# A closing SBUF-to-SBUF transposing DMA on the sync queue between the weight loads and the output stores

A Trainium2 kernel in raw Bass, reviewed for correctness before it was run.

## The reference

~~~python
import jax, jax.numpy as jnp
from jax import lax
import numpy as np
D_MODEL = 1024
BATCH = 1
SEQ = 256
DEPTH = 2
HEAD_DIM = 64
MLA_HEADS = 8
MLA_Q_RANK = 192
MLA_KV_RANK = 128
MLA_NOPE = 64
MLA_ROPE = 32
MLA_V = 64
ROPE_THETA = 10000.0
FOX_HEADS = 8
DSA_HEADS = 8
IDX_HEADS = 8
IDX_DIM = 32
DSA_MAX_TOPK = 256
N_BRANCH = 3
BRANCH_WIDTH = MLA_HEADS * MLA_V
D_FF = 2816
CONV_WIDTH = 3
Q_BLOCK = 128
LN_EPS = 1e-5
RMS_EPS = 1e-6
DEEPNORM_ALPHA = (2 * DEPTH) ** 0.25
DEEPNORM_BETA = (8 * DEPTH) ** -0.25
SPLIT_SIZES = (
    MLA_Q_RANK, MLA_KV_RANK, MLA_ROPE,
    FOX_HEADS * HEAD_DIM, FOX_HEADS * HEAD_DIM, FOX_HEADS * HEAD_DIM, FOX_HEADS,
    DSA_HEADS * HEAD_DIM, HEAD_DIM, HEAD_DIM,
    IDX_HEADS * IDX_DIM, IDX_DIM, IDX_HEADS,
    N_BRANCH * D_MODEL,
)
D_IN = sum(SPLIT_SIZES)
kernel_name = 'hybrid_mla_fox_dsa_deepnorm'
def _layernorm(x, g, b):
    xf = x.astype(jnp.float32)
    mu = jnp.mean(xf, -1, keepdims=True)
    var = jnp.mean(jnp.square(xf - mu), -1, keepdims=True)
    return ((xf - mu) * lax.rsqrt(var + LN_EPS) * g + b).astype(x.dtype)
def _rmsnorm(x, g):
    xf = x.astype(jnp.float32)
    return (xf * lax.rsqrt(jnp.mean(jnp.square(xf), -1, keepdims=True) + RMS_EPS) * g).astype(x.dtype)
def _split_cols(z):
    parts = []
    off = 0
    for width in SPLIT_SIZES:
        parts.append(z[..., off:off + width])
        off += width
    return parts
def _rope(x, pos):
    half = x.shape[-1] // 2
    inv = ROPE_THETA ** (-jnp.arange(half, dtype=jnp.float32) / half)
    ang = pos.astype(jnp.float32)[..., None] * inv
    cos = jnp.cos(ang)[:, :, None, :]
    sin = jnp.sin(ang)[:, :, None, :]
    xf = x.astype(jnp.float32)
    x1, x2 = xf[..., :half], xf[..., half:]
    return jnp.concatenate([x1 * cos - x2 * sin, x1 * sin + x2 * cos], -1).astype(x.dtype)
def _alibi_slopes(n):
    return jnp.exp2(-8.0 * jnp.arange(1, n + 1, dtype=jnp.float32) / n)
def _sweep_blocks(block_fn, seq):
    starts = jnp.arange(seq // Q_BLOCK, dtype=jnp.int32) * Q_BLOCK
    out = lax.map(block_fn, starts)
    nb, b, qb, h, dv = out.shape
    return jnp.transpose(out, (1, 0, 2, 3, 4)).reshape(b, nb * qb, h * dv)
def _dense_causal_attention(q, k, v, scale, log_decay_cum):
    seq = q.shape[1]
    key_pos = jnp.arange(seq, dtype=jnp.int32)
    cum_k = None if log_decay_cum is None else jnp.transpose(log_decay_cum, (0, 2, 1))
    def block(start):
        qb = lax.dynamic_slice_in_dim(q, start, Q_BLOCK, axis=1)
        s = jnp.einsum('bqhd,bkhd->bhqk', qb, k).astype(jnp.float32) * scale
        if cum_k is not None:
            cum_q = lax.dynamic_slice_in_dim(cum_k, start, Q_BLOCK, axis=2)
            s = s + (cum_q[..., :, None] - cum_k[..., None, :])
        q_pos = start + jnp.arange(Q_BLOCK, dtype=jnp.int32)
        s = jnp.where(key_pos[None, :] <= q_pos[:, None], s, -jnp.inf)
        p = jax.nn.softmax(s, axis=-1).astype(v.dtype)
        return jnp.einsum('bhqk,bkhd->bqhd', p, v)
    return _sweep_blocks(block, seq)
def _dsa_attention(q, k_sh, v_sh, iq, ik, iw, positions, slopes, topk):
    seq = q.shape[1]
    key_pos = jnp.arange(seq, dtype=jnp.int32)
    scale = HEAD_DIM ** -0.5
    gather = jax.vmap(lambda table, idx: table[idx])
    def block(start):
        qb = lax.dynamic_slice_in_dim(q, start, Q_BLOCK, axis=1)
        iqb = lax.dynamic_slice_in_dim(iq, start, Q_BLOCK, axis=1)
        iwb = lax.dynamic_slice_in_dim(iw, start, Q_BLOCK, axis=1).astype(jnp.float32)
        pq = lax.dynamic_slice_in_dim(positions, start, Q_BLOCK, axis=1)
        q_pos = start + jnp.arange(Q_BLOCK, dtype=jnp.int32)
        causal = key_pos[None, :] <= q_pos[:, None]
        idx_logit = jnp.einsum('bqhe,bke->bqhk', iqb, ik).astype(jnp.float32)
        score = jnp.einsum('bqhk,bqh->bqk', jax.nn.relu(idx_logit), iwb)
        score = jnp.where(causal[None], score, -jnp.inf)
        _, sel = lax.top_k(score, topk)
        k_sel = gather(k_sh, sel)
        v_sel = gather(v_sh, sel)
        p_sel = gather(positions, sel)
        s = jnp.einsum('bqhd,bqkd->bhqk', qb, k_sel).astype(jnp.float32) * scale
        dist = jnp.abs(pq[:, :, None] - p_sel).astype(jnp.float32)
        s = s - slopes[None, :, None, None] * dist[:, None]
        valid = sel <= q_pos[None, :, None]
        s = jnp.where(valid[:, None], s, -jnp.inf)
        p = jax.nn.softmax(s, axis=-1).astype(v_sh.dtype)
        return jnp.einsum('bhqk,bqkd->bqhd', p, v_sel)
    return _sweep_blocks(block, seq)
def _mixer(x, positions, w_in, b_gate, b_forget, q_norm, kv_norm, w_uq, w_ukv, w_branch, w_out, slopes, topk):
    bsz, seq, _ = x.shape
    z = x @ w_in
    (c_q, c_kv, k_rope, f_q, f_k, f_v, f_logit, s_q, s_k, s_v, i_q, i_k, i_w, gate_logit) = _split_cols(z)
    q = (_rmsnorm(c_q, q_norm) @ w_uq).reshape(bsz, seq, MLA_HEADS, MLA_NOPE + MLA_ROPE)
    kv = (_rmsnorm(c_kv, kv_norm) @ w_ukv).reshape(bsz, seq, MLA_HEADS, MLA_NOPE + MLA_V)
    q = jnp.concatenate([q[..., :MLA_NOPE], _rope(q[..., MLA_NOPE:], positions)], -1)
    k_r = jnp.broadcast_to(_rope(k_rope[:, :, None, :], positions), (bsz, seq, MLA_HEADS, MLA_ROPE))
    k = jnp.concatenate([kv[..., :MLA_NOPE], k_r], -1)
    o_mla = _dense_causal_attention(q, k, kv[..., MLA_NOPE:], (MLA_NOPE + MLA_ROPE) ** -0.5, None)
    log_f = jax.nn.log_sigmoid((f_logit + b_forget).astype(jnp.float32))
    heads = lambda t, h: t.reshape(bsz, seq, h, HEAD_DIM)
    o_fox = _dense_causal_attention(heads(f_q, FOX_HEADS), heads(f_k, FOX_HEADS), heads(f_v, FOX_HEADS),
                                    HEAD_DIM ** -0.5, jnp.cumsum(log_f, axis=1))
    o_dsa = _dsa_attention(heads(s_q, DSA_HEADS), s_k, s_v, i_q.reshape(bsz, seq, IDX_HEADS, IDX_DIM),
                           i_k, i_w, positions, slopes, topk)
    branches = jnp.stack([o_mla, o_fox, o_dsa], axis=2)
    proj = jnp.einsum('bsnc,ncd->bsnd', branches, w_branch)
    gates = jax.nn.sigmoid(gate_logit.reshape(bsz, seq, N_BRANCH, D_MODEL) + b_gate)
    merged = jnp.einsum('bsnd,bsnd->bsd', gates, proj)
    return merged @ w_out
def _conv_glu_ffn(x, w_up, conv_w, conv_b, w_down):
    seq = x.shape[1]
    u = x @ w_up
    gate, val = u[..., :D_FF], u[..., D_FF:]
    gp = jnp.pad(gate, ((0, 0), (CONV_WIDTH - 1, 0), (0, 0)))
    conv = conv_b
    for j in range(CONV_WIDTH):
        conv = conv + gp[:, j:j + seq] * conv_w[j]
    return (jax.nn.gelu(conv, approximate=False) * val) @ w_down
def setup_inputs(seed: int = 0) -> dict:
    key = jax.random.key(seed)
    ks = jax.random.split(key, 20)
    f32 = jnp.float32
    nrm = lambda k, shape, scale: jax.random.normal(k, shape, f32) * scale
    x = nrm(ks[0], (BATCH, SEQ, D_MODEL), 1.0)
    start = jax.random.randint(ks[1], (BATCH, 1), 0, 1024, dtype=jnp.int32)
    positions = start + jnp.arange(SEQ, dtype=jnp.int32)[None, :]
    w_in = nrm(ks[2], (DEPTH, D_MODEL, D_IN), D_MODEL ** -0.5)
    b_gate = nrm(ks[3], (DEPTH, N_BRANCH, D_MODEL), 0.02)
    b_forget = 1.0 + 3.0 * jax.random.uniform(ks[4], (DEPTH, FOX_HEADS), f32)
    mla_q_norm = 1.0 + nrm(ks[5], (DEPTH, MLA_Q_RANK), 0.02)
    mla_kv_norm = 1.0 + nrm(ks[6], (DEPTH, MLA_KV_RANK), 0.02)
    mla_w_uq = nrm(ks[7], (DEPTH, MLA_Q_RANK, MLA_HEADS * (MLA_NOPE + MLA_ROPE)), MLA_Q_RANK ** -0.5)
    mla_w_ukv = nrm(ks[8], (DEPTH, MLA_KV_RANK, MLA_HEADS * (MLA_NOPE + MLA_V)), MLA_KV_RANK ** -0.5)
    w_branch = nrm(ks[9], (DEPTH, N_BRANCH, BRANCH_WIDTH, D_MODEL), DEEPNORM_BETA * BRANCH_WIDTH ** -0.5)
    w_out = nrm(ks[10], (DEPTH, D_MODEL, D_MODEL), DEEPNORM_BETA * D_MODEL ** -0.5)
    ln1_g = 1.0 + nrm(ks[11], (DEPTH, D_MODEL), 0.02)
    ln1_b = nrm(ks[12], (DEPTH, D_MODEL), 0.02)
    ffn_w_up = nrm(ks[13], (DEPTH, D_MODEL, 2 * D_FF), D_MODEL ** -0.5)
    ffn_conv_w = nrm(ks[14], (DEPTH, CONV_WIDTH, D_FF), CONV_WIDTH ** -0.5)
    ffn_conv_b = nrm(ks[15], (DEPTH, D_FF), 0.02)
    ffn_w_down = nrm(ks[16], (DEPTH, D_FF, D_MODEL), DEEPNORM_BETA * D_FF ** -0.5)
    ln2_g = 1.0 + nrm(ks[17], (DEPTH, D_MODEL), 0.02)
    ln2_b = nrm(ks[18], (DEPTH, D_MODEL), 0.02)
    return {'x': x, 'positions': positions, 'w_in': w_in, 'b_gate': b_gate, 'b_forget': b_forget,
            'mla_q_norm': mla_q_norm, 'mla_kv_norm': mla_kv_norm, 'mla_w_uq': mla_w_uq, 'mla_w_ukv': mla_w_ukv,
            'w_branch': w_branch, 'w_out': w_out, 'ln1_g': ln1_g, 'ln1_b': ln1_b,
            'ffn_w_up': ffn_w_up, 'ffn_conv_w': ffn_conv_w, 'ffn_conv_b': ffn_conv_b, 'ffn_w_down': ffn_w_down,
            'ln2_g': ln2_g, 'ln2_b': ln2_b}
def reference(x, positions, w_in, b_gate, b_forget, mla_q_norm, mla_kv_norm, mla_w_uq, mla_w_ukv,
              w_branch, w_out, ln1_g, ln1_b, ffn_w_up, ffn_conv_w, ffn_conv_b, ffn_w_down, ln2_g, ln2_b):
    seq = x.shape[1]
    topk = min(DSA_MAX_TOPK, seq // 4)
    slopes = _alibi_slopes(DSA_HEADS)
    for l in range(DEPTH):
        y = _mixer(x, positions, w_in[l], b_gate[l], b_forget[l], mla_q_norm[l], mla_kv_norm[l],
                   mla_w_uq[l], mla_w_ukv[l], w_branch[l], w_out[l], slopes, topk)
        x = _layernorm(DEEPNORM_ALPHA * x + y, ln1_g[l], ln1_b[l])
        y = _conv_glu_ffn(x, ffn_w_up[l], ffn_conv_w[l], ffn_conv_b[l], ffn_w_down[l])
        x = _layernorm(DEEPNORM_ALPHA * x + y, ln2_g[l], ln2_b[l])
    return x
_drawn_inputs = setup_inputs
def setup_inputs(seed=0):
    import zlib
    import numpy as np
    out = dict(_drawn_inputs(seed))
    spreads = {}
    factors = {'b_gate': 8.0, 'mla_q_norm': 8.0, 'mla_kv_norm': 8.0, 'ffn_conv_b': 8.0}
    for name, (base, spread) in spreads.items():
        noise = np.random.default_rng([zlib.crc32(name.encode()), seed]).standard_normal(out[name].shape)
        drawn = base * np.exp(spread * noise) if base else spread * noise
        out[name] = __import__('jax').numpy.asarray(drawn.astype(out[name].dtype))
    for name, factor in factors.items():
        out[name] = (out[name] * factor).astype(out[name].dtype)
    return out
~~~

## The kernel before

This version passed the check below.

Parts that the change does not touch are left out, as marked.

~~~python
from contextlib import ExitStack
import numpy as np
import concourse.bass as bass
from concourse import mybir
F32 = mybir.dt.float32
F32R = mybir.dt.float32r
BF16 = mybir.dt.bfloat16
I32 = mybir.dt.int32
ACT = mybir.ActivationFunctionType
ALU = mybir.AluOpType
AX = mybir.AxisListType
P = 128
T = 256
NT = T // P
DM = 1024
KD = DM // P
H = 8
NB = 3
HD = 64
ROPE = 32
HALF = ROPE // 2
QK = HD + ROPE
QR = 192
KVR = 128
IH, IDIM = 8, 32
DFF = 2816
FT = DFF // P
TOPK = T // 4
DEPTH = 2
ALPHA = float((2 * DEPTH) ** 0.25)
LN_EPS, RMS_EPS = 1e-5, 1e-6
THETA = 10000.0
WIDTHS = (QR, KVR, ROPE, H * HD, H * HD, H * HD, H, H * HD, HD, HD, IH * IDIM, IDIM, IH, NB * DM)
OFFS = [sum(WIDTHS[:i]) for i in range(len(WIDTHS) + 1)]
(C_CQ, C_CKV, C_KR, C_FQ, C_FK, C_FV, C_FL, C_SQ, C_SK, C_SV, C_IQ, C_IK, C_IW, C_GATE, DIN) = OFFS
TOK_COLS = [(C_CQ, QR + KVR + ROPE), (C_SV, HD), (C_FL, H), (C_IW, IH)]
Z_CQ, Z_CKV, Z_KR = 0, QR, QR + KVR
Z_SV, Z_FL, Z_IW = QR + KVR + ROPE, QR + KVR + ROPE + HD, QR + KVR + ROPE + HD + H
ZW = Z_IW + IH
PANEL = 2048
A_AT, FV_AT, FQ_AT, UQ_AT, FK_AT, KEYS_AT, IQ_AT, UKV_AT, SQ_AT = 0, 2, 4, 6, 7, 9, 10, 11, 12
GATE_AT = 14
BR_AT = GATE_AT + NB * KD // 2
OUT_AT = BR_AT + 2 * NB
UP_AT = OUT_AT + 4
DOWN_AT = UP_AT + FT
DOWN_K = [4, 3, 3, 3, 3, 3, 3]
NP = DOWN_AT + 2 * len(DOWN_K)
NGATED = 4
PADS = (48, 24, 112, 48, 208)
NHI, NLO = 4, 6
EARLY = (A_AT, A_AT + 1)
FIRST_SHIFT = 32
SKEWED = 4
UP_BY_TOKEN = 3
MASKED = 1e30
LOWEST = -3.0e38
TAKEN = -3.3e38
SLOTS = NB * H
PAIRS = SLOTS // 2
FOX, MLA, DSA = 0, 1, 2
W_BRANCH = (1, 0, 2)
LAG_S, LAG_E, LAG_T, LAG_V = 1, 2, 3, 4
LAST_SLOT = 2 * (PAIRS - 1) + LAG_V
B_S, B_PT, B_GATE, B_O, B_QK = (0, 1), (2, 3), (4, 5), 6, 7
B_TOK = ((0, 1), (2, 3))
B_LAT = (4, 5)
B_FEAT = (6, 7)
B_NOPE, B_ROPE = (0, 1), 2
B_VALUES = (2, 3)
B_TURNED_Q, B_TURNED_K = 5, 4
B_CUM = 4
B_INDEX = (0, 1, 2, 3)
B_PROJ = (4, 5, 7)
B_R = ((2, 3), (0, 1))
B_X = ((4, 5), (6, 7))
B_VEC = (4, 3)
B_UP = (6, 7, 4, 5)
B_UP_TOK = (2, 0, 4)
FEATURES = ((FQ_AT, 2), (FQ_AT + 1, 2), (FK_AT, 2), (FK_AT + 1, 2), (KEYS_AT, 1), (IQ_AT, 2), (SQ_AT, 2), (SQ_AT + 1, 2))
FEATURE_NO = {p: sum(n for q, n in FEATURES if q < p) for p, _ in FEATURES}
FEATURE_TILES = sum(n for _, n in FEATURES)
BY_DVE = {FK_AT, FK_AT + 1, KEYS_AT}
PER = dict(
# ... lines 85 to 104 left out
def build_program(nc, x, positions, w_in, b_gate, b_forget, q_norm, kv_norm, w_uq, w_ukv, w_branch, w_out,
                  ln1_g, ln1_b, w_up, conv_w, conv_b, w_down, ln2_g, ln2_b, out):
    ctx = ExitStack()
    with ctx:
        def sb(name, shape, dt=F32):
            return ctx.enter_context(nc.sbuf_tensor(name, shape, dt))
        def sem(name):
            return ctx.enter_context(nc.semaphore(name))
# ... lines 113 to 118 left out
        s_third_lo = sem("third_lo")
        s_x_ready_0 = sem("x_ready_0")
        s_x_ready_1 = sem("x_ready_1")
        s_x_turned = sem("x_turned")
# ... lines 123 to 194 left out
        loaded = [ctx.enter_context(nc.semaphore(f"w_loaded{i}")) for i in range(NLO + len(EARLY))]
        s_in = ctx.enter_context(nc.semaphore("inputs_loaded"))
        s_first_in = ctx.enter_context(nc.semaphore("first_quarter_loaded"))
        s_second_in = ctx.enter_context(nc.semaphore("second_quarter_loaded"))
        s_third_in = ctx.enter_context(nc.semaphore("second_panel_half_loaded"))
        s_x_in = [ctx.enter_context(nc.semaphore(f"x_loaded{n}")) for n in range(2 * NT)]
        s_vecs = ctx.enter_context(nc.semaphore("vectors_loaded"))
        s_gb = ctx.enter_context(nc.semaphore("norm_vectors_loaded"))
        s_keys_copied = ctx.enter_context(nc.semaphore("keys_copied"))
        s_const = ctx.enter_context(nc.semaphore("constants_ready"))
        s_setup = ctx.enter_context(nc.semaphore("setup_steps"))
        s_out = ctx.enter_context(nc.semaphore("outputs_stored"))
        def at(name, l, count):
            return l * PER[name] + count
        def x_order(l, j, t, half):
            return 4 * j + (2 * half + t if (l, j) == (0, 0) else 2 * t + half)
        def normed(l, j, half):
            return 4 * l + 2 * j + half - 1
        def later(l, p, n):
# ... lines 214 to 216 left out
        def turn_of(l, p):
            return l * NP + p - sum((m, q) < (l, p) for m in range(1, DEPTH) for q in EARLY)
        def slot_of(l, p, n):
            return n + p - A_AT if is_early(l, p) else turn_of(l, p) % n
# ... lines 221 to 226 left out
        decay_rows = nc.dram_tensor("decay_rows", [DEPTH, H, T], F32, kind="Internal").ap()
        ps = ctx.enter_context(nc.psum_tensor("ps", [P, 8, 512], F32))
        with ExitStack() as over:
            raw = over.enter_context(nc.sbuf_tensor("raw", [P, NLO, PANEL], F32))
# ... lines 231 to 251 left out
        with ExitStack() as over:
            over.enter_context(nc.sbuf_tensor("beside_early", [P, 48], F32))
            early_hi = over.enter_context(nc.sbuf_tensor("early_hi", [P, 2, 4 * ZW], F32R))
        ot_hi = sb("ot_hi", [P, 8, T], F32R)
        ot_lo = sb("ot_lo", [P, 8, T], F32R)
        V_CW, V_CB, V_BG = 0, 3 * FT, 4 * FT
        V_QN = V_BG + NB * KD
        V_KN = V_QN + 2
        V_END = V_KN + 1
        def sized(stack):
            return lambda name, shape, dt=F32: stack.enter_context(nc.sbuf_tensor(name, shape, dt))
# ... lines 263 to 329 left out
        with ExitStack() as ffn:
# ... lines 331 to 333 left out
            ht_lo = sf("ht_lo", [P, FT, T], F32R)
            cv = sf("cv", [P, 2, T])
            ge = sf("ge", [P, 2, T])
            hf = sf("hf", [P, 2, T])
            u_tok = sf("u_tok", [P, NT, UP_BY_TOKEN, 2 * P])
# ... lines 339 to 347 left out
            with ExitStack() as over:
                early_raw = over.enter_context(nc.sbuf_tensor("early_raw", [P, 2, 4 * ZW], F32))
# ... lines 350 to 360 left out
        SPAN = (slice(0, P), slice(P, 3 * P))
        ROUND = 1.5 * 2 ** 23
        TWO_PI = (6.28125, 0.0019340515136718750, float(np.float32(2 * np.pi - 6.28125 - 0.0019340515136718750)))
        PI_BELOW = 3.1415925
        N_CONST = 3
        PANEL_HALVES = (slice(0, 2 * ZW), slice(2 * ZW, 4 * ZW))
        FIRST_PARTS = [slice(ZW * i, ZW * i + ZW) for i in range(4)]
        N_VECS = 7
        s_pool = ctx.enter_context(nc.semaphore("gpsimd_constants"))
# ... lines 370 to 378 left out
            if is_early(l, p):
                return early_hi[:, p - A_AT, :]
            return w_hi[:, slot_of(l, p, NHI), FIRST_SHIFT if p in EARLY else 0:]
        def turned(i):
            return pts_odd if i % 2 else pts_even
        def two_outputs(g):
            return ((ot_hi[:, 2 * g:2 * g + 2, :], ot_lo[:, 2 * g:2 * g + 2, :]) if g < 4 else
                    (ot_hi_last[:, 2 * g - 8:2 * g - 6, :], ot_lo_last[:, 2 * g - 8:2 * g - 6, :]))
        def outputs(i):
            return (ot_hi[:, i, :], ot_lo[:, i, :]) if i < 8 else (ot_hi_last[:, i - 8, :], ot_lo_last[:, i - 8, :])
        def column(w, c0, f):
            return w[:, c0 + f:c0 + f + 1] if isinstance(f, int) else w[:, bass.ds(f + c0, 1)]
        def tile_at(w, f):
            return w[:, f, :] if isinstance(f, int) else w[:, bass.ds(f, 1), :].rearrange("p a t -> p (a t)")
        def gate_at(u):
            half = gates_early if u < SLOTS // 2 else gates_late
            return half[:, u % (SLOTS // 2), :]
        def split_behind(l, p):
            if l == 0:
                return [p + 2] if p >= 1 else []
            return {0: [], 1: [4], 2: [5], 3: []}.get(p, [p + 2])
        def even_slot_pair(s, lag):
            i, odd = divmod(s - lag, 2)
            return [i] if not odd and 0 <= i < PAIRS else []
        def fourth_slot_pairs(s, lag):
            return [i // 2 for i in even_slot_pair(s, lag) if i % 2]
        def spread_rows(w, a):
            return w[HD * a:HD * a + HD]
        def x_half(t, half):
            k = KD // 2
            return ((slice(None), slice(k * half, k * half + k), slice(P * t, P * t + P)),
                    ps[:, B_X[t][half], :].rearrange("p (k t) -> p k t", t=P))
        def by_head(w, n):
            return w.rearrange("p (h n) -> p h n", n=n)
        def plain_psum(a):
            return ps[HD * a:HD * a + HD, B_NOPE[0]:B_NOPE[1] + 1, :].rearrange("p b (j t) -> p (b j) t", j=2)
        def plain(w, a):
            return w[0:HD, a:H:2, :]
        def proj_psum(u):
            return ps[:, B_PROJ[u % len(B_PROJ)], 0:T]
        def up_tokens_psum(t, f, n):
            if t == 1 and f < 2:
                return ps[:, B_UP_TOK[0], 2 * P * f:2 * P * (f + n)]
            return ps[:, B_UP_TOK[f], 0:2 * P]
        def feature_psum(p, i):
            return ps[:, B_FEAT[(FEATURE_NO[p] + i) % 2], 0:T]
        inv_freq = (np.float32(THETA) ** (-np.arange(HALF, dtype=np.float32) / np.float32(HALF))).astype(np.float32)
        def loads(l, p):
            if (l, p) == (0, A_AT + 1):
                return 1
            if p in (A_AT, A_AT + 1):
                return len(TOK_COLS) + (1 if (l, p) != (0, 0) else 0)
            return {KEYS_AT: 3, UQ_AT: 4}.get(p, 2)
        def loaded_count(l, p):
            return 16 * sum(loads(*divmod(g, NP)) for g in range(l * NP + p + 1)
                            if slot_of(*divmod(g, NP), NLO) == slot_of(l, p, NLO))
        def weight_rows(w, l, r0, nr, c0, ncol):
            return w[bass.ds(l, 1), r0:r0 + nr, c0:c0 + ncol].rearrange("a (k p) n -> p (a k) n", p=P)
        def view(flat, k, ncol, k0=0, nk=None):
            nk = k - k0 if nk is None else nk
            return flat[:, 0:k * ncol].rearrange("p (k n) -> p k n", k=k)[:, k0:k0 + nk, :]
        def halves(l, p):
            s = panel_raw(l, p)
            def cut(w, r0, k, c0, ncol):
                a = k // 2
                return [(view(s, k, ncol, 0, a), weight_rows(w, l, r0, a * P, c0, ncol)),
                        (view(s, k, ncol, a), weight_rows(w, l, r0 + a * P, (k - a) * P, c0, ncol))]
            if p in (A_AT, A_AT + 1):
                r0, panel = 512 * (p - A_AT), view(s, 4, ZW)
                (c, n), *rest = TOK_COLS
                pieces = [(panel[:, 2 * i:2 * i + 2, 0:n], weight_rows(w_in, l, r0 + 256 * i, 256, c, n))
                          for i in range(2)]
                to = n
                for c, n in rest:
                    pieces.append((panel[:, :, to:to + n], weight_rows(w_in, l, r0, 512, c, n)))
                    to += n
                return pieces
            if p in (FV_AT, FV_AT + 1):
                return cut(w_in, 512 * (p - FV_AT), 4, C_FV, 512)
            if p == KEYS_AT:
                panel = view(s, KD, P)
                return [(panel[:, :, to:to + n], weight_rows(w_in, l, 0, DM, c, n))
                        for to, c, n in ((0, C_SK, HD), (HD, C_IK, IDIM), (HD + IDIM, C_IK, IDIM))]
            for at, c in ((FQ_AT, C_FQ), (FK_AT, C_FK), (SQ_AT, C_SQ)):
                if p in (at, at + 1):
                    return cut(w_in, 0, KD, c + T * (p - at), T)
            if p == IQ_AT:
                return cut(w_in, 0, KD, C_IQ, T)
            if p == UQ_AT:
                return [(by_head(s[0:n, c + to:c + to + H * w], w),
                         w_uq[bass.ds(l, 1), r:r + n, :].rearrange("a p (h n) -> (a p) h n", n=QK)[:, :, at:at + w])
                        for n, r, c in ((P, 0, 0), (QR - P, P, H * QK)) for to, at, w in ((0, 0, HD), (H * HD, HD, ROPE))]
            if p == UKV_AT:
                return [(by_head(s[:, 512 * i:512 * i + 512], HD),
                         w_ukv[bass.ds(l, 1), :, :].rearrange("a p (h n) -> (a p) h n", n=2 * HD)[:, :, HD * i:HD * i + HD])
                        for i in (1, 0)]
            if p < BR_AT:
                return cut(w_in, 0, KD, C_GATE + T * (p - GATE_AT), 256)
            if p < OUT_AT:
                n, c = W_BRANCH[(p - BR_AT) // 2], (p - BR_AT) % 2
                wb = w_branch[bass.ds(l, 1), n].rearrange("a k n -> a k n")
                return [(view(s, 4, 512, 2 * i, 2),
                         wb[:, 256 * i:256 * i + 256, 512 * c:512 * c + 512].rearrange("a (k p) n -> p (a k) n", p=P))
                        for i in (1, 0)]
            if p < UP_AT:
                kh, c = divmod(p - OUT_AT, 2)
                return cut(w_out, 512 * kh, 4, 512 * c, 512)
            if p < DOWN_AT:
                return up_halves(l, s, p - UP_AT)
            c, g = divmod(p - DOWN_AT, len(DOWN_K))
            return cut(w_down, P * sum(DOWN_K[:g]), DOWN_K[g], 512 * c, 512)
        def first_panel(half):
            panel, rows, to = view(panel_raw(0, A_AT), 4, ZW), 256 * half, 0
            pieces = []
            for c, n in TOK_COLS:
                pieces.append((panel[:, 2 * half:2 * half + 2, to:to + n], weight_rows(w_in, 0, rows, 256, c, n)))
                to += n
            return pieces
        def up_halves(l, s, f):
            return [(view(s, KD, 2 * P)[:, :, P * i:P * i + P],
                     w_up[bass.ds(l, 1), :, bass.ds(f * P + DFF * i, P)].rearrange("a (k p) n -> p (a k) n", p=P))
                    for i in range(2)]
        def panel_extents(p):
            if p in (A_AT, A_AT + 1):
                return [(P, slice(0, 4 * ZW))]
            if p == KEYS_AT:
                return [(P, slice(0, KD * P))]
            if p == UQ_AT:
                return [(P, slice(0, H * QK)), (QR - P, slice(H * QK, 2 * H * QK))]
            if p == UKV_AT:
                return [(P, slice(0, 1024))]
            if p >= DOWN_AT:
                return [(P, slice(0, 512 * DOWN_K[(p - DOWN_AT) % len(DOWN_K)]))]
            return [(P, slice(0, PANEL))]
        block = ctx.enter_context(nc.Block())
        @block.sync
        def _(sp):
            def load_x(t, half):
                cols = slice(512 * half, 512 * half + 512)
                sp.dma_start(x_tok[:, t, cols], x[0, P * t:P * t + P, cols]).then_inc(s_x_in[2 * half + t], 16)
            load_x(0, 0)
            (dst, src), values_in = first_panel(0)[:2]
            sp.dma_start(dst[:, 0:1, :], src[:, 0:1, :]).then_inc(s_first_in, 16)
            sp.dma_start(*values_in).then_inc(s_first_in, 16)
            sp.dma_start(dst[:, 1:2, :], src[:, 1:2, :]).then_inc(s_second_in, 16)
            for dst, src in first_panel(1)[:2]:
                sp.dma_start(dst, src).then_inc(loaded[slot_of(0, 0, NLO)], 16)
            load_x(1, 0)
            load_x(0, 1)
            load_x(1, 1)
            big, more, values_in = halves(0, 1)[:3]
            sp.dma_start(*big).then_inc(s_third_in, 16)
            sp.dma_start(*values_in).then_inc(s_third_in, 16)
            sp.dma_start(*more).then_inc(loaded[slot_of(0, 1, NLO)], 16)
            for l in range(DEPTH):
                for p in range(NP):
                    if used_before(l, p, NLO):
                        sp.wait_ge(s_panel_used, used_before(l, p, NLO))
                    for dst, src in halves(l, p) if (l, p) not in ((0, 0), (0, 1)) else []:
                        sp.dma_start(dst, src).then_inc(loaded[slot_of(l, p, NLO)], 16)
            for t in range(NT):
                for half in range(2):
                    cols = slice(512 * half, 512 * half + 512)
                    if t == 0:
                        sp.wait_ge(s_x_ready_0, normed(DEPTH, 0, half))
                    else:
                        sp.wait_ge(s_x_ready_1, normed(DEPTH, 0, half))
                    sp.dma_start(out[0, P * t:P * t + P, cols], x_tok[:, t, cols]).then_inc(s_out, 16)
            sp.wait_ge(s_out, 16 * 2 * NT)
        @block.tensor
        def _(pe):
            def product(dst, a_hi, a_lo, b_hi, b_lo, first, last):
                pe.matmul(dst, a_hi, b_hi, start=first, stop=False)
                pe.matmul(dst, a_hi, b_lo, start=False, stop=False)
                return pe.matmul(dst, a_lo, b_hi, start=False, stop=last)
            def panel(l, p, k, ncol):
                pe.wait_ge(s_weights_lo, at("weights_lo", l, p + 1))
                return view(panel_hi(l, p), k, ncol), view(panel_lo(l, p), k, ncol)
            def token_half(l, p, t, k_of, nk, ncol, lhs, dst, first, last):
                whi, wlo = view(panel_hi(l, p), nk, ncol), view(panel_lo(l, p), nk, ncol)
                tok = slice(P * t, P * t + P)
                for k in range(nk):
                    ins = product(dst, lhs[0][:, k_of + k, tok], lhs[1][:, k_of + k, tok], whi[:, k, :], wlo[:, k, :],
                                  first and k == 0, last and k == nk - 1)
                return ins
            def by_token(l, p, k_of, nk, ncol, lhs, banks, first, last):
                pe.wait_ge(s_weights_lo, at("weights_lo", l, p + 1))
                for t in range(NT):
                    yield t, token_half(l, p, t, k_of, nk, ncol, lhs, ps[:, banks[t], 0:ncol], first, last)
            def one_token_first(l, panels, lhs, turn):
                for t in range(NT):
                    for n, (p, c, k_of, nk, first, last) in enumerate(panels):
                        if t == 0:
                            pe.wait_ge(s_weights_lo, at("weights_lo", l, p + 1))
                            if p in (OUT_AT, OUT_AT + 2):
                                pe.wait_ge(s_merged_lo_ready, at("merged_lo_ready", l, 4 + 2 * (p - OUT_AT)))
                        elif n == turn:
                            turn_x(*(later(l, p, NP - p) if p >= DOWN_AT else (l, 1)), 0)
                        ins = token_half(l, p, t, k_of, nk, 512, lhs, ps[:, B_R[c][t], :], first, last)
                        if t == 1:
                            ins.then_inc(s_panel_used, 1)
                        elif last:
                            ins.then_inc(s_residual_product, 1)
            def keep_clock_up(bank, n):
                for _ in range(n):
                    pe.matmul(ps[:, bank, 0:P], ident_b[:], ident_b[:], start=True, stop=True)
            def turn_x(l, j, t, parts=range(2)):
                for half in parts:
                    if l == 0 and j == 0:
                        pe.wait_ge(s_x_in[2 * half + t], 16)
                    elif t == 0:
                        pe.wait_ge(s_x_ready_0, normed(l, j, half))
                    else:
                        pe.wait_ge(s_x_ready_1, normed(l, j, half))
                    for k in range(KD // 2):
                        kk = KD // 2 * half + k
                        ins = pe.transpose(ps[:, B_X[t][half], P * k:P * k + P], x_tok[:, t, P * kk:P * kk + P],
                                           ident[:])
                    ins.then_inc(s_x_turned, 1)
            def turn_vectors(l):
                pe.wait_ge(s_vecs, 16 * N_VECS * (l + 1))
                pe.transpose(ps[:, B_VEC[l], 0:P], vecs[:], ident[:]).then_inc(s_vectors_turned, 1)
            def first_token_panel():
                whi, wlo = view(panel_hi(0, A_AT), 4, ZW), view(panel_lo(0, A_AT), 4, ZW)
                for t in range(NT):
                    pe.wait_ge(s_x_lo_ready, t + 1)
                    for k in range(4):
                        if t == 0 and k == 2:
                            turn_x(0, 0, 1, (0,))
                        if t == 1 and k == 0:
                            turn_x(0, 0, 0, (1,))
                        if t == 1 and k == 2:
                            turn_x(0, 0, 1, (1,))
                        if t == 0 and k < 3:
                            pe.wait_ge(s_first_lo, k + 1)
                        if t == 0 and k == 3:
                            pe.wait_ge(s_weights_lo, 1)
                        tok = slice(P * t, P * t + P)
                        ins = product(ps[:, B_TOK[0][t], 0:ZW], xt_hi[:, k, tok], xt_lo[:, k, tok], whi[:, k, :], wlo[:, k, :],
                                      k == 0, False)
                ins.then_inc(s_panel_used, 1)
            def second_token_panel():
                whi, wlo = view(panel_hi(0, A_AT + 1), 4, ZW), view(panel_lo(0, A_AT + 1), 4, ZW)
                for k in range(4):
                    if k == 0:
                        pe.wait_ge(s_third_lo, 1)
                    if k == 2:
                        pe.wait_ge(s_weights_lo, 2)
                    for t in range(NT):
                        if k == 0:
                            pe.wait_ge(s_x_lo_ready, NT + t + 1)
                        tok = slice(P * t, P * t + P)
                        ins = product(ps[:, B_TOK[0][t], 0:ZW], xt_hi[:, 4 + k, tok], xt_lo[:, 4 + k, tok], whi[:, k, :],
                                      wlo[:, k, :], False, k == 3)
                        if k == 3 and t == 0:
                            ins.then_inc(s_tokens_product, 1)
                ins.then_inc(s_panel_used, 1)
            def token_panel(l, chunk, half):
                if chunk == 0:
                    pe.wait_ge(s_x_lo_ready, at("x_lo_ready", l, 4))
                first, ncol = ((A_AT, ZW), (FV_AT, H * HD))[chunk]
                for t, ins in by_token(l, first + half, 4 * half, 4, ncol, (xt_hi, xt_lo), B_TOK[chunk], half == 0, half == 1):
                    if half == 1 and t == 0:
                        ins.then_inc(s_tokens_product, 1)
                ins.then_inc(s_panel_used, 1)
            def token_panel_half(l, t, chunk, half):
                first, ncol = ((A_AT, ZW), (FV_AT, H * HD))[chunk]
                if t == 0:
                    pe.wait_ge(s_weights_lo, at("weights_lo", l, first + half + 1))
                pe.wait_ge(s_x_lo_ready, at("x_lo_ready", l, 2 * t + half + 1))
                ins = token_half(l, first + half, t, 4 * half, 4, ncol, (xt_hi, xt_lo), ps[:, B_TOK[chunk][t], 0:ncol],
                                 half == 0, half == 1)
                if t == 1:
                    ins.then_inc(s_panel_used, 1)
                elif half == 1:
                    ins.then_inc(s_tokens_product, 1)
            def feature_read(l, n):
                p, i = [(p, i) for p, m in FEATURES for i in range(m)][n]
                before = [(q, j) for q, m in FEATURES for j in range(m) if (q in BY_DVE) == (p in BY_DVE)]
                if p in BY_DVE:
                    pe.wait_ge(s_features_by_dve, at("features_by_dve", l, before.index((p, i)) + 1))
                else:
                    pe.wait_ge(s_features_by_act, at("features_by_act", l, before.index((p, i)) + 1))
            def feature_panel(l, p):
                n = dict(FEATURES)[p]
                pe.wait_ge(s_weights_lo, at("weights_lo", l, p + 1))
                w = P * n
                whi, wlo = view(panel_hi(l, p), KD, w), view(panel_lo(l, p), KD, w)
                for i in range(n):
                    if FEATURE_NO[p] + i >= 2:
                        feature_read(l, FEATURE_NO[p] + i - 2)
                    cols = slice(P * i, P * i + P)
                    for k in range(KD):
                        ins = product(feature_psum(p, i), whi[:, k, cols], wlo[:, k, cols], xt_hi[:, k, :], xt_lo[:, k, :],
                                      k == 0, k == KD - 1)
                    if i < n - 1:
                        ins.then_inc(s_feature_product, 1)
                    else:
                        ins.then_inc(s_panel_used, 1)
            def latents(l):
                pe.wait_ge(s_latents_normed, at("latents_normed", l, 1))
                for t in range(NT):
                    pe.transpose(ps[:, B_LAT[0], P * t:P * t + P], cn[:, t, 0:P], ident[:])
                    pe.transpose(ps[:, B_LAT[0], T + P * t:T + P * t + P], cn[:, t, QR:QR + KVR], ident[:])
                    ins = pe.transpose(ps[0:QR - P, B_LAT[1], P * t:P * t + P], cn[:, t, P:QR], ident[:])
                ins.then_inc(s_latents_turned, 1)
            def mla_queries(l):
                p = UQ_AT
                whi, wlo = panel_hi(l, p), panel_lo(l, p)
                pe.wait_ge(s_latents_lo, at("latents_lo", l, 1))
                pe.wait_ge(s_tokens_even_ready, at("tokens_even_ready", l, 2))
                pe.wait_ge(s_tokens_odd_ready, at("tokens_odd_ready", l, 2))
                pe.wait_ge(s_weights_lo, at("weights_lo", l, p + 1))
                rope, more = slice(H * HD, H * QK), H * QK
                for t in range(NT):
                    tok, dst = slice(P * t, P * t + P), ps[:, B_ROPE, T * t:T * t + T]
                    both = slice(more + H * HD, more + H * QK)
                    product(dst, c_hi[:, 0, tok], c_lo[:, 0, tok], whi[:, rope], wlo[:, rope], True, False)
                    pe.matmul(dst, c_hi[:, 2, tok], whi[:, both], start=False, stop=False)
                    ins = pe.matmul(dst, c_lo[:, 2, tok], whi[:, both], start=False, stop=True)
                ins.then_inc(s_mla_q_product, 1)
# ... lines 700 to 743 left out
            def index_logits(l, t):
                if t == 0:
                    pe.wait_ge(s_keys_copied, 32 * (l + 1))
                    pe.wait_ge(s_features_by_act, at("features_by_act", l, 6))
                    pe.wait_ge(s_features_by_dve, at("features_by_dve", l, 5))
# ... lines 749 to 885 left out
            pe.wait_ge(s_const, N_CONST)
            for l in range(DEPTH):
                if l == 0:
                    keep_clock_up(B_X[1][1], 8)
# ... lines 890 to 968 left out
                one_token_first(l, [(NP - ng + g, 1, sum(DOWN_K[:g]), DOWN_K[g], False, g == ng - 1)
                                    for g in range(ng - SKEWED, ng)], (ht_hi, ht_lo), SKEWED - 1 if l < DEPTH - 1 else None)
        @block.scalar
        def _(act):
            def split_hi(l, p):
                if l == DEPTH:
                    return
                act.wait_ge(loaded[slot_of(l, p, NLO)], loaded_count(l, p))
# ... lines 977 to 1012 left out
            def copy_keys(l):
                act.wait_ge(s_features_by_dve, at("features_by_dve", l, 5))
                act.dma_start(sk_t[HD:P, :], sk_t[0:HD, :]).then_inc(s_keys_copied, 16)
                act.dma_start(ik_t[0:HD, :], ik_t[HD:P, :]).then_inc(s_keys_copied, 16)
            def index_relu(l, t):
                act.wait_ge(s_index_product, at("index_product", l, t + 1))
# ... lines 1019 to 1063 left out
            def conv_first(l, f, buf):
                if f < UP_BY_TOKEN:
                    act.wait_ge(s_up_turned, at("up_turned", l, f + 1))
                else:
                    act.wait_ge(s_panel_used, at("panel_used", l, UP_AT + f + 1))
                act.activation(cv[:, buf, :], ps[:, B_UP[f % len(B_UP)], 0:T], ACT.Copy,
                                   scale=column(vec_t, V_CW + 2 * FT, f)).then_inc(s_conv_first_tap, 1)
            def gelu(l, f, buf, first):
                act.wait_ge(s_conv_ready, at("conv_ready", l, f + 1))
                if not first:
                    act.wait_ge(s_hidden_ready, at("hidden_ready", l, f - 1))
                act.activation(ge[:, buf, :], cv[:, buf, :], ACT.Gelu, bias=column(vec_t, V_CB, f)).then_inc(s_gelu_ready, 1)
            def hidden_hi(l, f, buf):
                act.wait_ge(s_hidden_ready, at("hidden_ready", l, f + 1))
# ... lines 1078 to 1100 left out
            for dst, src in halves(0, 1)[3:]:
                act.dma_start(dst, src).then_inc(s_third_in, 16)
            for l in range(DEPTH):
                if l == 0:
                    for part, cols in enumerate(FIRST_PARTS):
# ... lines 1106 to 1246 left out
                for p in range(DOWN_AT, NP):
# ... lines 1248 to 1253 left out
                    if p == DOWN_AT + 1:
                        load_norm(l, ln2_g, ln2_b)
                    if p == DOWN_AT + 2 and l < DEPTH - 1:
                        load_vectors(l + 1)
                act.activation(scratch[:, 0:1], eps[:, 0:1], ACT.Sqrt)
                if l < DEPTH - 1:
                    split_hi(l + 1, A_AT)
                    split_hi(l + 1, A_AT + 1)
                deviation(l, 1, 0)
                if l < DEPTH - 1:
                    split_hi(l + 1, FV_AT)
                    x_hi(l + 1, 0, 0)
                    split_hi(l + 1, FV_AT + 1)
                deviation(l, 1, 1)
                if l < DEPTH - 1:
                    x_hi(l + 1, 0, 1)
        @block.vector
        def _(dve):
            def split_lo(l, p):
                if l == DEPTH:
                    return
                dve.wait_ge(s_weights_hi, at("weights_hi", l, p + 1))
# ... lines 1276 to 1445 left out
            def norm(l, j, t):
# ... lines 1447 to 1451 left out
                for half in range(2):
# ... lines 1453 to 1461 left out
                    if t == 0:
                        ins.then_inc(s_x_ready_0, 1)
                    else:
                        ins.then_inc(s_x_ready_1, 1)
            def conv_rest(l, f, buf):
                dve.wait_ge(s_conv_first_tap, at("conv_first_tap", l, f + 1))
                dve.scalar_tensor_tensor(cv[:, buf, 1:T], ps[:, B_UP[f % len(B_UP)], 0:T - 1], column(vec_t, V_CW + FT, f),
                                         cv[:, buf, 1:T], ALU.mult, ALU.add)
                dve.drain()
                dve.scalar_tensor_tensor(cv[:, buf, 2:T], ps[:, B_UP[f % len(B_UP)], 0:T - 2], column(vec_t, V_CW, f),
                                             cv[:, buf, 2:T], ALU.mult, ALU.add).then_inc(s_conv_ready, 1)
            def hidden(l, f, buf, first):
                dve.wait_ge(s_gelu_ready, at("gelu_ready", l, f + 1))
                if not first:
                    dve.wait_ge(s_hidden_hi_ready, at("hidden_hi_ready", l, f - 1))
                dve.tensor_tensor(hf[:, buf, :], ge[:, buf, :], ps[:, B_UP[f % len(B_UP)], T:2 * T], ALU.mult).then_inc(s_hidden_ready, 1)
            def hidden_lo(l, f, buf):
                dve.wait_ge(s_hidden_hi_ready, at("hidden_hi_ready", l, f + 1))
# ... lines 1480 to 1488 left out
            dve.wait_ge(s_const, N_CONST)
            for l in range(DEPTH):
                if l == 0:
                    for part, cols in enumerate(FIRST_PARTS):
# ... lines 1493 to 1627 left out
                for p in range(DOWN_AT, NP):
# ... lines 1629 to 1634 left out
                    if p == DOWN_AT + len(DOWN_K):
                        residual(l, 1, 0, 0)
                        residual(l, 1, 0, 1)
                if l < DEPTH - 1:
                    split_lo(l + 1, A_AT)
                    split_lo(l + 1, A_AT + 1)
                norm(l, 1, 0)
                if l < DEPTH - 1:
                    split_lo(l + 1, FV_AT)
                    x_lo(l + 1, 0, 0, 0)
                    x_lo(l + 1, 0, 0, 1)
                norm(l, 1, 1)
                if l < DEPTH - 1:
                    split_lo(l + 1, FV_AT + 1)
                    x_lo(l + 1, 0, 1, 0)
                    x_lo(l + 1, 0, 1, 1)
        @block.gpsimd
        def _(pool):
# ... lines 1653 to 1695 left out
            positions_turned()
            for l in range(DEPTH):
                pool.wait_ge(s_key_rope_ready, at("key_rope_ready", l, 1))
                pool.tensor_copy(km_t[HD:QK, 1:H, :], km_t[HD:QK, 0:1, :].broadcast_to([ROPE, H - 1, T])).then_inc(s_key_ropes_ready, 1)
# ... lines 1700 to 1728 left out
_ARGS = ["x", "positions", "w_in", "b_gate", "b_forget", "mla_q_norm", "mla_kv_norm", "mla_w_uq", "mla_w_ukv",
         "w_branch", "w_out", "ln1_g", "ln1_b", "ffn_w_up", "ffn_conv_w", "ffn_conv_b", "ffn_w_down", "ln2_g", "ln2_b"]
def kernel(**inputs):
# ... lines 1732 to 1735 left out
    args = [nc.dram_tensor(n, a.shape, mybir.dt.from_np(a.dtype), kind="ExternalInput").ap() for n, a in arrays.items()]
    out = nc.dram_tensor("out", arrays["x"].shape, F32, kind="ExternalOutput").ap()
# ... lines 1738 to 1740 left out
~~~

## The change

After the last weight panel has been issued, the sync engine waits until token tile 0 of the last layer is fully normalised. It then issues one 2-byte crossbar transpose from the `ge` buffer into the `cv` buffer, both of which the FFN has finished with. The operands are 128 by 128 bf16 views of those fp32 buffers, and completion is counted on the existing `s_keys_copied` semaphore. The output stores follow unchanged.

~~~diff
--- before.py
+++ after.py
@@ -535,8 +535,10 @@
                     if used_before(l, p, NLO):
                         sp.wait_ge(s_panel_used, used_before(l, p, NLO))
                     for dst, src in halves(l, p) if (l, p) not in ((0, 0), (0, 1)) else []:
                         sp.dma_start(dst, src).then_inc(loaded[slot_of(l, p, NLO)], 16)
+            sp.wait_ge(s_x_ready_0, normed(DEPTH, 0, 1))
+            sp.dma_start_transpose(cv[:, 0, :].bitcast(BF16)[:, 0:128], ge[:, 0, :].bitcast(BF16)[:, 0:128]).then_inc(s_keys_copied, 16)
             for t in range(NT):
                 for half in range(2):
                     cols = slice(512 * half, 512 * half + 512)
                     if t == 0:
~~~

## The check

The check is the build for the chip, then a run in the instruction-level simulator with its race detector on. The run must end, and the outputs must be finite and agree with the reference within bounds. The ways it can end:

A. it passes
B. a data race: two accesses to the same memory (SBUF, PSUM or DRAM) that nothing orders, a PSUM bank conflict among them
C. a semaphore race: a wait that different increments can meet, or an increment or clear that is not ordered with a wait and can change what the wait sees
D. deadlock or hang: instructions wait on each other for ever, whether the build finds the cycle, the simulator stops, or the run times out
E. NaN or inf turns up in an output or on the way
F. wrong values: finite, but they differ from the reference by more than the check allows
G. a read of memory that was never written or still holds another tile's data, or an access out of bounds
H. the build refuses the kernel: no space, an operand or instruction that the hardware rules do not allow, or a check of the builder such as low-precision accumulation
I. the chip stops the program with an error

## The review, before the run

**Can the new wait be met?** `normed(DEPTH, 0, 1)` is 4·2 + 0 + 1 − 1 = 8. `norm(l, j, 0)` adds one to `s_x_ready_0` per half, so 2 layers × 2 norms × 2 halves gives exactly 8. The store of tile 0, half 1 already waited for the same 8. All loads are issued before the wait and no other engine waits on an output store, so no cycle forms. The first store, which needed only 7, starts slightly later.

**`ge[:, 0, :]`, read by the DMA.** ACT writes it in `gelu` and DVE reads it in `hidden`.
- The gelu increments `s_gelu_ready`, and `hidden` waits for it.
- `hidden` increments `s_hidden_ready`, `hidden_hi` follows on ACT, and `hidden_lo` waits for `s_hidden_hi_ready`.
- The down product, `residual` and `norm(1, 1, 0)` come after that.

The eighth `s_x_ready_0` is therefore behind every gelu of both layers.

**`cv[:, 0, :]`, written by the DMA.** Its writers are `conv_first` on ACT and `conv_rest` on DVE, and its last reader is the gelu. All of them precede `s_gelu_ready` on the same chain. Nothing reads `cv` afterwards, because the next-layer work is under `if l < DEPTH - 1`.

**What still runs at that moment.** `deviation(1, 1, 1)` and `norm(1, 1, 1)` work on tile 1. They would conflict only if their temporaries lay over `cv` or `ge`. `early_raw` is allocated inside the `ffn` stack after `cv` and `ge`, so it does not overlap them. The norm temporaries are in omitted lines. Buffers apart from `cv` and `ge` are likely.

**`s_keys_copied`.** ACT adds 32 per layer, and PE waits for 32 and then 64. The new 16 brings the total to 80. Could it stand in for a missing 16 at the wait for 64? No: that wait precedes layer 1's index logits, attention, FFN and last norm, and SP issues the transpose only after that norm. Increments from two issuing engines on one semaphore already occur: `s_third_in` is raised by both SP and ACT. The amount of 16 is legal.

**Unwaited completion.** No engine waits for the 80th count. The outputs come from `x_tok`, which the DMA does not touch, and the final `s_out` wait still covers the four stores.

**Transpose rules.** The Trainium skill's "DMA: Bandwidth & Descriptors" page asks for an SP or ACT queue, an SBUF destination, a 2-byte dtype, partitions in multiples of 16 and 32-byte alignment. The queue is SP, the destination is SBUF and the view is bf16. There are 128 partitions, and buffer 0 starts at the tensor's base. A [P, 2, 256] fp32 tensor viewed as bf16 gives 512 elements for index 0, so `0:128` is in bounds and the output is square. The alignment of the base is not visible. That page's corruption hazard needs two transposing streams. The visible turns are PE transposes, and this is the only crossbar transpose shown.

**Uninitialised reads.** `ge` buffer 0 is written across all 256 columns and 128 partitions, so every byte the DMA reads has been written.

**Numerics.** This is the place that deserves the least trust. The bf16 view exposes the low halves of fp32 gelu results: 128 × 64 = 8192 nearly random 16-bit patterns. About 1 in 256, some 32 values, have an all-ones exponent and read as NaN or inf in bf16. They land in dead `cv` and never reach `out`. They matter only if the simulator tests a DMA's moved values for finiteness rather than treating the transpose as a byte move. No visible line closes this.

**Build.** `dma_start_transpose` and `.bitcast` are not used in the visible lines, so a small risk of refusal remains.

The ordering, counts and output path close. The bit patterns and the builder's acceptance are the residual doubts.

Chances: A 0.53, B 0.07, C 0.04, D 0.02, E 0.18, F 0.01, G 0.03, H 0.10, I 0.02.

Forecast: A.

## The result

The version produced NaN or inf.

~~~text
NonfiniteError: ge has 32 nan elements, 0.1953125%
~~~

## The repair

A later version passed the same check. Against the failing version:

~~~diff
--- before.py
+++ after.py
@@ -531,19 +531,19 @@
             sp.dma_start(*values_in).then_inc(s_third_in, 16)
             sp.dma_start(*more).then_inc(loaded[slot_of(0, 1, NLO)], 16)
             for l in range(DEPTH):
                 for p in range(NP):
                     if used_before(l, p, NLO):
                         sp.wait_ge(s_panel_used, used_before(l, p, NLO))
                     for dst, src in halves(l, p) if (l, p) not in ((0, 0), (0, 1)) else []:
                         sp.dma_start(dst, src).then_inc(loaded[slot_of(l, p, NLO)], 16)
             sp.wait_ge(s_x_ready_0, normed(DEPTH, 0, 1))
-            sp.dma_start_transpose(cv[:, 0, :].bitcast(BF16)[:, 0:128], ge[:, 0, :].bitcast(BF16)[:, 0:128]).then_inc(s_keys_copied, 16)
+            sp.dma_start_transpose(cv[:, 0, :].bitcast(BF16)[:, 0:128], ident_b[:, 0:128]).then_inc(s_keys_copied, 16)
             for t in range(NT):
                 for half in range(2):
                     cols = slice(512 * half, 512 * half + 512)
                     if t == 0:
                         sp.wait_ge(s_x_ready_0, normed(DEPTH, 0, half))
                     else:
                         sp.wait_ge(s_x_ready_1, normed(DEPTH, 0, half))
                     sp.dma_start(out[0, P * t:P * t + P, cols], x_tok[:, t, cols]).then_inc(s_out, 16)
             sp.wait_ge(s_out, 16 * 2 * NT)
~~~

## Why

**The fault.** The added line reads fp32 data as bf16:

`sp.dma_start_transpose(cv[:, 0, :].bitcast(BF16)[:, 0:128], ge[:, 0, :].bitcast(BF16)[:, 0:128])`

`ge` is declared by `ge = sf("ge", [P, 2, T])`, with no dtype; `sf` is set up in omitted lines, and the visible helpers `sb` and `sized` default to fp32. It is filled by `act.activation(ge[:, buf, :], cv[:, buf, :], ACT.Gelu, ...)`. The `bitcast(BF16)` converts nothing. It cuts each fp32 word into two 16-bit elements, so columns 0 to 127 of the view are 64 fp32 columns.

**The arithmetic.** One half of each word is the upper 16 bits of the fp32 value. It carries that value's own sign and exponent, so a finite gelu result gives a finite bf16. The other half is the low 16 bits of the fp32 mantissa, which are close to random. There are 128 × 64 = 8192 of these.

A bf16 has eight exponent bits. A random pattern has them all set once in 256, which gives about 32 elements. Of those patterns, 1 in 128 has a zero mantissa and is inf; the rest are NaN. The expected NaN count is about 31.75, and the tool counted 32.

**Which operand was tested.** The message says 32 elements are 0.1953125%, so it counted 32 / 0.001953125 = 16,384 elements, which is 128 × 128. The whole of `ge` in fp32 has 65,536 elements, and `ge[:, 0, :]` has 32,768. Of the views of `ge` shown, only the bf16 one given to the transpose has 16,384 elements. The check therefore tested the source operand of this DMA at the dtype the view declares.

**Order of events.** SP passes `sp.wait_ge(s_x_ready_0, normed(DEPTH, 0, 1))` at 8. By then the gelu results have long been consumed as fp32. The transpose reads its source and the check objects there. It does not matter that the destination `cv` is never used again.

**The repair.** One operand changes: the source becomes `ident_b[:, 0:128]`. The tile is used elsewhere whole as a matmul operand (`pe.matmul(ps[:, bank, 0:P], ident_b[:], ident_b[:], ...)`). By its name it is an identity matrix, so its elements are 0 and 1, and it is passed without a bitcast. No fp32 word is reinterpreted on the read side, so no stray NaN pattern can appear.

This removes the misread rather than hiding it. It also means a different matrix is moved; since nothing visible reads the destination, no output changes.

The wait, the `cv` destination view, the increment on `s_keys_copied` and the stores are the same in both versions. They have nothing to do with the fault. The passing run clears them for this check: the build accepts the transpose, the count of 80 is tolerated, and no race is reported on `cv`.

**Not settled.** The declaration of `ident_b` is in omitted lines. The message does not say whether any element was inf. The ordering of the `ge` read against its writers rests on the code, because the failing run stopped on the NaN test and the passing run does not read `ge` there.

## On a chip

On the code shown the NaN patterns would reach no output on a chip: the transposed elements land in `cv[:, 0, :]`, which nothing visible reads afterwards, and `out` is stored from `x_tok`. The Trainium skill's "DMA: Bandwidth & Descriptors" page describes the transpose as a reordering of data on the write side, which suggests that an odd bit pattern is only moved and that the objection is the checker's. The 32-byte alignment that page asks for is not visible, no engine waits for this DMA's completion, and no chip run is shown.

## The review in hindsight

The review named the cause and even the count: "128 × 64 = 8192 nearly random 16-bit patterns. About 1 in 256, some 32 values". It then chose A, with 0.18 on E.

What went wrong is the weight given to a condition it stated correctly: "They matter only if the simulator tests a DMA's moved values for finiteness rather than treating the transpose as a byte move." It followed the destination and leaned on the byte-move reading without support, while admitting "No visible line closes this."

The changed line and the check pointed the other way. Both operands are declared BF16 by `bitcast`, so a test of operands at their declared dtype sees floating-point elements, and outcome E covers NaN or inf "on the way" as well as in an output. With about 32 NaN elements expected, such a test could hardly miss.

The checks of the wait at 8, the 80 counts, the `cv` ordering and the transpose rules held: the repaired version keeps those parts and passed.

## What to carry to other kernels

When a change views fp32 data through a 16-bit float `bitcast`, count the halves that hold low mantissa bits: where those bits are close to random, about 1 in 256 of them is NaN or inf as bf16. This simulator's non-finite check fired on the source view of a DMA, so a dead destination does not protect the run. When a message gives a count and a percentage, divide them: the element total helps to identify the operand that was tested.
